# A change to a kernel

A Trainium2 kernel in Tile for eight cores. Each change is traced through the code before it is run; then its result is given, and at the end why.

## The inputs

From the reference program:

~~~python
D_MODEL = 1024
BATCH = 1
SEQ = 512
DEPTH = 1
DILATED_GROUPS = ((128, 1), (512, 4), (2048, 16))
N_ATT_GROUPS = 3
ATT_HEADS_PER_GROUP = 4
ATT_HEAD_DIM = 128
ATT_WIDTH = N_ATT_GROUPS * ATT_HEADS_PER_GROUP * ATT_HEAD_DIM
ATT_OUT_WIDTH = ATT_HEADS_PER_GROUP * ATT_HEAD_DIM
ATT_Q_BLOCK = 128
ROPE_THETA = 500000.0
ROPE_DIMS = ATT_HEAD_DIM // 4
MLSTM_HEADS = 4
MLSTM_WIDTH = D_MODEL
MLSTM_HEAD_DIM = MLSTM_WIDTH // MLSTM_HEADS
MLSTM_CHUNK = 64
CONV_WIDTH = 4
D_FF = ((8 * D_MODEL // 3 + 127) // 128) * 128
RMS_EPS = 1e-6
COL_SIZES = (ATT_WIDTH, ATT_WIDTH, ATT_WIDTH, 2 * MLSTM_WIDTH, MLSTM_WIDTH, MLSTM_WIDTH,
             MLSTM_HEADS, MLSTM_HEADS, D_MODEL, D_MODEL)
IN_WIDTH = 3 * ATT_WIDTH + 4 * MLSTM_WIDTH + 2 * MLSTM_HEADS + 2 * D_MODEL
kernel_name = 'hybrid_dilated_attn_mlstm_macaron_block'
_drawn_inputs = setup_float32
def setup_float32(seed: int = 0) -> dict:
    key = jax.random.key(0)
    ks = jax.random.split(key, 24)
    f32 = jnp.float32
    def dense(k, fan_in, shape):
        return jax.random.normal(k, (DEPTH,) + shape, f32) * (fan_in ** -0.5)
    def gain(k, n):
        return 1.0 + 0.05 * jax.random.normal(k, (DEPTH, n), f32)
    return {
        'x': jax.random.normal(ks[0], (BATCH, SEQ, D_MODEL), f32),
        'ffn1_pre_g': gain(ks[1], D_MODEL),
        'ffn1_w_gate': dense(ks[2], D_MODEL, (D_MODEL, D_FF)),
        'ffn1_w_up': dense(ks[3], D_MODEL, (D_MODEL, D_FF)),
        'ffn1_w_down': dense(ks[4], D_FF, (D_FF, D_MODEL)),
        'ffn1_post_g': gain(ks[5], D_MODEL),
        'mix_pre_g': gain(ks[6], D_MODEL),
        'w_in': dense(ks[7], D_MODEL, (D_MODEL, IN_WIDTH)),
        'conv_w': dense(ks[8], CONV_WIDTH, (CONV_WIDTH, 2 * MLSTM_WIDTH)),
        'conv_b': 0.01 * jax.random.normal(ks[9], (DEPTH, 2 * MLSTM_WIDTH), f32),
        'mlstm_i_bias': 0.1 * jax.random.normal(ks[10], (DEPTH, MLSTM_HEADS), f32),
        'mlstm_f_bias': jnp.linspace(3.0, 6.0, MLSTM_HEADS, dtype=f32)[None, :]
                        + 0.1 * jax.random.normal(ks[11], (DEPTH, MLSTM_HEADS), f32),
        'mlstm_head_g': gain(ks[12], MLSTM_WIDTH),
        'w_att_branch': dense(ks[13], ATT_OUT_WIDTH, (ATT_OUT_WIDTH, D_MODEL)),
        'w_mlstm_branch': dense(ks[14], MLSTM_WIDTH, (MLSTM_WIDTH, D_MODEL)),
        'w_out': dense(ks[15], D_MODEL, (D_MODEL, D_MODEL)),
        'mix_post_g': gain(ks[16], D_MODEL),
        'ffn2_pre_g': gain(ks[17], D_MODEL),
        'ffn2_w_gate': dense(ks[18], D_MODEL, (D_MODEL, D_FF)),
        'ffn2_w_up': dense(ks[19], D_MODEL, (D_MODEL, D_FF)),
        'ffn2_w_down': dense(ks[20], D_FF, (D_FF, D_MODEL)),
        'ffn2_post_g': gain(ks[21], D_MODEL),
    }
def setup_float32(seed=0):
    import zlib
    import numpy as np
    out = dict(_drawn_inputs(seed))
    spreads = {}
    factors = {'conv_b': 8.0, 'mlstm_i_bias': 200.0, 'ffn2_post_g': 3.476}
    for name, (base, spread) in spreads.items():
        noise = np.random.default_rng([zlib.crc32(name.encode()), seed]).standard_normal(out[name].shape)
        drawn = base * np.exp(spread * noise) if base else spread * noise
        out[name] = __import__('jax').numpy.asarray(drawn.astype(out[name].dtype))
    for name, factor in factors.items():
        out[name] = (out[name] * factor).astype(out[name].dtype)
    return out
def setup_inputs():
    return {k: jnp.asarray(v).astype(jnp.bfloat16) for k, v in setup_float32(0).items()}
~~~

## The kernel

This version passes the check below.

~~~python
import math
import numpy as np
import ml_dtypes
import concourse.bass as bass
from concourse import mybir
BF = mybir.dt.bfloat16
F32 = mybir.dt.float32
I32 = mybir.dt.int32
AF = mybir.ActivationFunctionType
OP = mybir.AluOpType
AX = mybir.AxisListType
RG = [list(range(8))]
EPS = 1e-6
W8 = ("core_a", "core_b", "hbm")
HT = 256
NEG = -1e9
C2 = 0.140625
def input_shard_spec():
    spec = {}
    for f in ("ffn1", "ffn2"):
        spec[f + "_w_gate"] = (None, None, W8)
        spec[f + "_w_up"] = (None, None, W8)
        spec[f + "_w_down"] = (None, W8, None)
    spec["w_att_branch"] = (None, None, W8)
    spec["w_mlstm_branch"] = (None, None, W8)
    spec["w_out"] = (None, W8, None)
    return spec
def _consts():
    p = np.arange(128)[:, None]
    ident = np.eye(128, dtype=np.float32)
    masks = []
    for width, window, dil in ((256, 128, 1), (512, 512, 4), (512, 2048, 16)):
        s_rel = np.arange(width)[None, :] - (width - 128)
        dist = p - s_rel
        ok = (dist >= 0) & (dist % dil == 0) & (dist <= window)
        masks.append(np.where(ok, 0.0, NEG))
    half = 16
    inv = 500000.0 ** (-(np.arange(half, dtype=np.float64) * 2.0 / 32))
    ang = np.arange(512)[None, :] * inv[:, None]
    cos = np.concatenate([np.cos(ang), np.cos(ang)], 0)
    sin = np.concatenate([np.sin(ang), np.sin(ang)], 0)
    rot = np.zeros((32, 32))
    for i in range(16):
        rot[16 + i, i] = -1.0
        rot[i, 16 + i] = 1.0
    cb = np.concatenate([ident] + masks, 1).astype(ml_dtypes.bfloat16)
    cr = np.concatenate([cos, sin, rot], 1).astype(ml_dtypes.bfloat16)
    big = np.where(p > np.arange(128)[None, :], 1e30, 0.0)
    cf = np.concatenate([ident, big], 1).astype(np.float32)
    return cb, cf, cr
class Weaver:
    def __init__(self):
        self.clock = 0.0
        self.done = set()
    def run(self, *streams):
        live = []
        for prio, (name, gen, deps) in enumerate(streams):
            live.append([prio, name, gen, deps, self.clock])
        while live:
            best = None
            for st in live:
                if not all(d in self.done for d in st[3]):
                    continue
                key = (max(st[4], self.clock), st[0])
                if best is None or key < best[0]:
                    best = (key, st)
            assert best is not None, [st[1] for st in live]
            st = best[1]
            self.clock = max(self.clock, st[4])
            try:
                y = next(st[2])
            except StopIteration:
                self.done.add(st[1])
                for o in live:
                    if st[1] in o[3]:
                        o[4] = max(o[4], self.clock)
                live.remove(st)
                continue
            if isinstance(y, tuple):
                st[4] = self.clock + y[1]
            else:
                self.clock += y
                st[4] = self.clock
def kernel(tc, ins, outs):
    nc = tc.nc
    out = outs[0][0]
    x = ins["x"][0]
    pid = nc.partition_id()
    par = pid % 2
    hd = pid // 2
    cb_np, cf_np, cr_np = _consts()
    cb_d = nc.inline_tensor(cb_np, name="cbconst")
    cr_d = nc.inline_tensor(cr_np, name="crconst")
    cf_d = nc.inline_tensor(cf_np, name="cfconst")
    with tc.sbuf_pool(name="wt", bufs=1) as wp, tc.sbuf_pool(name="wk", bufs=2) as kp, \
            tc.psum_pool(name="ps", bufs=8) as pp:
        def bank(shape, dt=F32):
            return pp.tile(shape, dt, name="bk", tag="bk")
        early = tc.sbuf_pool(name="early", bufs=2)
        ep = early.__enter__()
        xr = ep.tile([128, 4, 1024], BF, name="xr", bufs=1)
        cb = wp.tile([128, cb_np.shape[1]], BF, name="cb")
        cr = wp.tile([32, cr_np.shape[1]], BF, name="cr")
        cf = wp.tile([128, 256], F32, name="cf")
        gr = wp.tile([48, 128], BF, name="gr")
        g1 = wp.tile([8, 128], BF, name="g1")
        gr2 = wp.tile([18, 128], BF, name="gr2")
        cbr = wp.tile([1, 4, 128], BF, name="cbr")
        own = wp.tile([64, 1024], BF, name="own")
        ifb = wp.tile([128, 2], BF, name="ifb")
        wT = wp.tile([128, 8, 6, 128], BF, name="wT")
        wV = wp.tile([128, 8, 3, 128], BF, name="wV")
        wG = wp.tile([128, 8, 2, 128], BF, name="wG")
        wa = wp.tile([128, 4, 128], BF, name="wa")
        wm = wp.tile([128, 8, 128], BF, name="wm")
        wo = wp.tile([128, 1024], BF, name="wo")
        def vec(nm):
            return ins[nm][0].rearrange("(a c) -> a c", c=128)
        def ffn_tiles(f):
            wg = wp.tile([128, 8, 352], BF, name=f + "g", tag="wg")
            wu = wp.tile([128, 8, 352], BF, name=f + "u", tag="wu")
            wd = wp.tile([128, 3, 1024], BF, name=f + "d", tag="wd")
            return wg, wu, wd
        def load_w(f, nm, t):
            for k in (0, 4):
                nc.sync.dma_start(out=t[:, k:k + 4], in_=ins[f + nm][0].rearrange("(k p) c -> p k c", p=128)[:, k:k + 4])
        def load_dn(f, t):
            ds = ins[f + "_w_down"][0]
            nc.sync.dma_start(out=t[2][:, 0:2], in_=ds[0:256, :].rearrange("(k p) c -> p k c", p=128))
            nc.sync.dma_start(out=t[2][:96, 2], in_=ds[256:352, :])
        def gate(dst, src):
            nc.vector.tensor_copy(dst, src)
        w1 = ffn_tiles("ffn1")
        win = ins["w_in"][0].rearrange("(k p) c -> p k c", p=128)
        e1 = hd * 128 + hd * par * 128
        a_off = [0, 1536, 512, 2048, 1024, 2560]
        m_off = [4608, 4736, 5632, 5760, 7680, 7808]
        def load_x(a):
            nc.sync.dma_start(out=xr[:, a], in_=x[a * 128:(a + 1) * 128, :])
        nc.sync.dma_start(out=xr[:, 0], in_=x[0:128, :])
        nc.scalar.dma_start(out=xr[:, 1], in_=x[128:256, :])
        nc.scalar.dma_start(out=cb[:, 0:128], in_=cb_d[:, 0:128])
        nc.scalar.dma_start(out=g1[:], in_=vec("ffn1_pre_g"))
        load_w("ffn1", "_w_gate", w1[0])
        load_w("ffn1", "_w_up", w1[1])
        load_dn("ffn1", w1)
        nc.sync.dma_start(out=xr[:, 2:4], in_=x[256:512, :].rearrange("(a p) d -> p a d", p=128))
        for h in range(2):
            nc.gpsimd.dma_start(out=own[32 * h:32 * h + 32, :], in_=x[bass.ds(pid * 32 + 256 * h, 32), :])
        for i, nm in enumerate(("ffn1_pre_g", "ffn1_post_g", "mix_pre_g", "mix_post_g", "ffn2_pre_g", "ffn2_post_g")):
            nc.sync.dma_start(out=gr[8 * i:8 * i + 8, :], in_=vec(nm))
        for j in range(6):
            nc.sync.dma_start(out=wT[:, :, j], in_=win[:, :, bass.ds(e1 + par * (m_off[j] - a_off[j]) + a_off[j], 128)])
        nc.gpsimd.dma_start(out=gr2[0:2, :], in_=ins["mlstm_head_g"][0, bass.ds(hd * 256, 256)].rearrange("(a c) -> a c", c=128))
        for i in range(2):
            nc.gpsimd.dma_start(out=gr2[2 + 8 * i:10 + 8 * i, :], in_=ins["conv_w"][0, :, bass.ds(hd * 256 + 1024 * i, 256)].rearrange("j (a c) -> j a c", c=128))
        def load_V(src):
            nc.gpsimd.tensor_copy(wV[0:1, 0, 0, 0:1], src)
            for j in range(2):
                nc.sync.dma_start(out=wV[:, :, j], in_=win[:, :, bass.ds(e1 + par * (6656 + 128 * j - 3072 - 512 * j) + 3072 + 512 * j, 128)])
            for i, nm in enumerate(("mlstm_i_bias", "mlstm_f_bias")):
                nc.sync.dma_start(out=ifb[:, i:i + 1], in_=ins[nm][0:1, bass.ds(hd, 1)].to_broadcast([128, 1]))
            nc.sync.dma_start(out=cf[:], in_=cf_d[:, :])
            nc.sync.dma_start(out=wV[:, :, 2], in_=win[:, :, bass.ds(hd * 128 - hd * par * 127 + par * (8704 - 4096) + 4096, 128)])
        def load_mid(src):
            gate(cb[0:1, 128:129], src)
            nc.sync.dma_start(out=cb[:, 128:], in_=cb_d[:, 128:])
            nc.sync.dma_start(out=cr[:], in_=cr_d[:, :])
            for i in range(2):
                nc.sync.dma_start(out=cbr[0:1, 2 * i:2 * i + 2, :].rearrange("p a c -> p (a c)"), in_=ins["conv_b"][0:1, bass.ds(hd * 256 + 1024 * i, 256)])
        def load_G(src):
            nc.gpsimd.tensor_copy(wG[0:1, 0, 0, 0:1], src)
            for j in range(2):
                nc.sync.dma_start(out=wG[:, :, j], in_=win[:, :, bass.ds(pid * 128 + 8712 + 1024 * j, 128)])
            nc.sync.dma_start(out=wa[:], in_=ins["w_att_branch"][0].rearrange("(k p) c -> p k c", p=128))
        def load_F(src):
            w2 = ffn_tiles("ffn2")
            gate(wm[0:1, 0, 0:1], src)
            nc.sync.dma_start(out=wm[:], in_=ins["w_mlstm_branch"][0].rearrange("(k p) c -> p k c", p=128))
            nc.sync.dma_start(out=wo[:], in_=ins["w_out"][0])
            gate(w2[0][0:1, 0, 0:1], src)
            load_w("ffn2", "_w_gate", w2[0])
            load_w("ffn2", "_w_up", w2[1])
            load_dn("ffn2", w2)
            box["w2"] = w2
        ident = cb[:, 0:128]
        mask = [cb[:, 128:384], cb[:, 384:896], cb[:, 896:1408]]
        cosT = cr[:, 0:512]
        sinT = cr[:, 512:1024]
        rotM = cr[:, 1024:1056]
        identf = cf[:, 0:128]
        bigm = cf[:, 128:256]
        epsc = wp.tile([128, 1], F32, name="epsc")
        nc.vector.memset(epsc[:], EPS)
        ones = wp.tile([128, 128], BF, name="ones")
        nc.vector.memset(ones[:], 1.0)
        one1 = wp.tile([128, 1], F32, name="one1")
        nc.vector.memset(one1[:], 1.0)
        onesf = wp.tile([128, HT], F32, name="onesf")
        nc.vector.memset(onesf[:], 1.0)
        onesb = wp.tile([1, HT], BF, name="onesb")
        nc.vector.memset(onesb[:], 1.0)
        gT1 = wp.tile([128, 8], F32, name="gT1")
        def rsqrt(v, n, dt=F32, p=128):
            y = kp.tile([p, n], F32, name=f"rsy{n}")
            t = kp.tile([p, n], F32, name=f"rst{n}")
            o = kp.tile([p, n], dt, name=f"rso{n}")
            nc.vector.tensor_scalar(y[:].bitcast(I32), v[:].bitcast(I32), -0.5, 1597463007.0, op0=OP.mult, op1=OP.add)
            nc.vector.tensor_tensor(t[:], y[:], y[:], op=OP.mult)
            nc.vector.scalar_tensor_tensor(t[:], t[:], 0.375, v[:], op0=OP.mult, op1=OP.mult)
            nc.vector.scalar_tensor_tensor(t[:], t[:], -1.25, t[:], op0=OP.add, op1=OP.mult)
            nc.vector.scalar_tensor_tensor(o[:], t[:], 0.703125, y[:], op0=OP.add, op1=OP.mult)
            return o
        hx = ep.tile([128, 8, 512], BF, name="hx", bufs=1)
        W = Weaver()
        def pre_x(a):
            junk = ep.tile([128, 1024], BF, name="junk")
            ss = kp.tile([128, 1], F32, name="ss")
            if a % 2 == 0:
                nc.scalar.activation(junk[:], xr[:, a], AF.Square, accum_out=ss[:])
            else:
                nc.vector.scalar_tensor_tensor(junk[:], xr[:, a], 1.0, xr[:, a], op0=OP.mult, op1=OP.mult, accum_out=ss[:])
            yield ("w", 1.2)
            rt = kp.tile([128, 1], F32, name="rt")
            nc.scalar.activation(rt[:], ss[:], AF.Sqrt, bias=epsc[:], scale=1.0 / 1024)
            rr = kp.tile([128, 1], F32, name="rr")
            nc.vector.reciprocal(rr[:], rt[:])
            dx = kp.tile([128, 128], BF, name="dx")
            nc.vector.tensor_scalar(dx[:], ident, rr[:], None, op0=OP.mult)
            yield ("w", 0.8)
            yield from spread(a, dx)
        def setup_g1():
            yield ("w", 1.5)
            pg = bank([128, 8], BF)
            nc.tensor.transpose(pg[:], g1[:], cb[0:8, 0:8])
            nc.vector.tensor_copy(gT1[:], pg[:])
        def pre_x2():
            yield ("w", 3.0)
            v = kp.tile([128, 2], F32, name="ssv")
            for a in (2, 3):
                junk = ep.tile([128, 1024], BF, name="junk")
                nc.vector.scalar_tensor_tensor(junk[:], xr[:, a], 1.0, xr[:, a], op0=OP.mult, op1=OP.mult, accum_out=v[:, a - 2:a - 1])
                yield ("w", 1.2)
            nc.vector.tensor_scalar(v[:], v[:], C2 / 1024, C2 * EPS, op0=OP.mult, op1=OP.add)
            r = rsqrt(v, 2)
            yield ("w", 1.2)
            for a in (2, 3):
                dx = kp.tile([128, 128], BF, name="dx")
                nc.vector.tensor_scalar(dx[:], ident, r[:, a - 2:a - 1], None, op0=OP.mult)
                yield ("w", 0.4)
                yield from spread(a, dx)
        def spread(a, dx):
            for q in range(2):
                pt = bank([128, 4, 128])
                for j in range(4):
                    d = 4 * q + j
                    nc.tensor.matmul(pt[:, j], lhsT=xr[:, a, 128 * d:128 * d + 128], rhs=dx[:], start=True, stop=True)
                hq = hx[:, 4 * q:4 * q + 4, 128 * a:128 * a + 128]
                if q == 0:
                    nc.vector.tensor_tensor(hq, pt[:], gT1[:, 0:4].unsqueeze(2).to_broadcast([128, 4, 128]), op=OP.mult)
                else:
                    for j in range(4):
                        nc.scalar.activation(hq[:, j], pt[:, j], AF.Copy, scale=gT1[:, 4 + j:5 + j])
                yield 0.43
            yield ("w", 1.0)
        gT = wp.tile([128, 48], F32, name="gT")
        xs = [wp.tile([128, 8, 32], F32, name=f"xs{h}") for h in range(2)]
        def gcol(i):
            return gT[:, 8 * i:8 * i + 8]
        def setup_own():
            yield ("w", 9.0)
            pg = bank([128, 48], BF)
            nc.tensor.transpose(pg[:], gr[:], cb[0:48, 0:48])
            nc.vector.tensor_copy(gT[:], pg[:])
            po = bank([128, 8, 64], BF)
            for d in range(8):
                nc.tensor.transpose(po[:, d], own[:, 128 * d:128 * d + 128], cb[0:64, 0:64])
            for h in range(2):
                nc.vector.tensor_copy(xs[h][:], po[:, :, 32 * h:32 * h + 32])
            yield 0.5
        def exchange(dst, src, kind, pat, stream):
            with tc.collective(replica_groups=RG, shared_outs=[dst], sems=1, stream=stream) as cc:
                (recv,) = cc.sems
                inc = cc.remote_dma_broadcast_einops(dst, src, remote_sem=recv, **{kind: pat})
                cc.wait_inc(recv, inc, acquire=[dst])
        def a2a(nm, src, h, q):
            rcv = kp.tile([128, 8, 128], BF, name=f"{nm}{q}", tag=f"rcv{q}")
            exchange(rcv[:], src[:].rearrange("p s d f -> p s (d f)"), "rearrange", "R P S F -> S P R F", f"s{h}{q}")
            return rcv
        def srcs(nm):
            return [kp.tile([128, 8, 4, 32], BF, name=f"{nm}{q}", tag=f"src{q}") for q in range(2)]
        def evict_part(i, src, ps, sc=None):
            o = src[i // 2][:, :, 2 * (i % 2):2 * (i % 2) + 2, :].rearrange("p s d f -> p d s f")
            v = ps[:].rearrange("p d (s f) -> p d s f", f=32)
            if i % 2 == 0:
                nc.scalar.activation(o, v, AF.Copy, scale=sc or 1.0)
            elif sc:
                nc.vector.tensor_scalar(o, v, sc, None, op0=OP.mult)
            else:
                nc.vector.tensor_copy(o, v)
        MS = ((0, 128), (128, 128), (256, 96))
        def ffn(nm, h, rhs, w, box, hook=None, lat=3.5):
            wg, wu, wd = w()
            act = kp.tile([128, 3, HT], BF, name=nm + "act", tag="act")
            for m, (o, sz) in enumerate(MS):
                ps = bank([128, 2, HT])
                for j, ww in ((0, wg), (1, wu)):
                    for k in range(8):
                        nc.tensor.matmul(ps[:sz, j], lhsT=ww[:, k, o:o + sz], rhs=rhs(k), start=k == 0, stop=k == 7)
                        if k == 3 or (k == 7 and j == 0):
                            yield 0.52
                sg = kp.tile([128, HT], BF, name="sg")
                nc.scalar.activation(sg[:sz], ps[:sz, 0], AF.Silu)
                nc.vector.tensor_tensor(act[:sz, m], ps[:sz, 1], sg[:sz], op=OP.mult)
                yield 0.52
            yield ("w", 0.7)
            src = srcs(nm + "src")
            box[nm] = []
            for i in range(4):
                ps = bank([128, 2, HT])
                for j in range(2):
                    d = 2 * i + j
                    for m, (o, sz) in enumerate(MS):
                        nc.tensor.matmul(ps[:, j], lhsT=wd[:sz, m, 128 * d:128 * d + 128], rhs=act[:sz, m], start=m == 0, stop=m == 2)
                evict_part(i, src, ps)
                if i % 2 == 1:
                    box[nm].append(a2a(nm + "rcv", src[i // 2], h, i // 2))
                yield 0.8
            if hook:
                hook(box[nm][0][0:1, 0, 0:1])
            yield ("w", lat)
        def bc(ap2):
            return ap2.unsqueeze(1).to_broadcast([128, 8, 32])
        def sumsq(sq):
            ps = bank([128, 32])
            for d in range(8):
                nc.tensor.matmul(ps[:], lhsT=ones[:], rhs=sq[:, d], start=d == 0, stop=d == 7)
            v = kp.tile([128, 32], F32, name="nv")
            nc.vector.tensor_scalar(v[:], ps[:], C2 / 1024, C2 * EPS, op0=OP.mult, op1=OP.add)
            return rsqrt(v, 32)
        def total(ps, rcv):
            for q in range(2):
                for r in range(8):
                    nc.tensor.matmul(ps[:, 4 * q:4 * q + 4], lhsT=ident, rhs=rcv[q][:, r].rearrange("p (d f) -> p d f", f=32), start=r == 0, stop=r == 7)
        def post_norm(h, rcv, gi, half):
            ps = bank([128, 8, 32])
            total(ps, rcv)
            sq = kp.tile([128, 8, 32], BF, name="nsq")
            nc.scalar.activation(sq[:], ps[:], AF.Square)
            u = kp.tile([128, 8, 32], F32, name="nu")
            nc.vector.scalar_tensor_tensor(u[:], ps[:], half, gcol(gi).unsqueeze(2).to_broadcast([128, 8, 32]), op0=OP.mult, op1=OP.mult)
            yield 1.05
            yield ("w", 0.6)
            rr = sumsq(sq)
            nc.vector.tensor_tensor(u[:], u[:], bc(rr[:]), op=OP.mult)
            nc.vector.tensor_tensor(xs[h][:], xs[h][:], u[:], op=OP.add)
            yield 0.2
        def pre_norm(nm, h, gi, box, hook=None):
            sq = kp.tile([128, 8, 32], BF, name="psq")
            nc.scalar.activation(sq[:], xs[h][:], AF.Square)
            u = kp.tile([128, 8, 32], F32, name="pu")
            nc.vector.tensor_tensor(u[:], xs[h][:], gcol(gi).unsqueeze(2).to_broadcast([128, 8, 32]), op=OP.mult)
            W.done.add(nm + "psq")
            yield ("w", 2.2)
            rr = sumsq(sq)
            hl = kp.tile([128, 8, 32], BF, name=nm + "hl", tag="hl")
            nc.vector.tensor_tensor(hl[:], u[:], bc(rr[:]), op=OP.mult)
            ev = kp.tile([128, 8, 8, 32], BF, name=nm + "ev", tag="ev")
            exchange(ev[:], hl[:], "repeat", "R p d f -> S p d R f", f"s{h}")
            box[nm] = ev
            if hook:
                hook(hl[0:1, 0, 0:1])
            yield 0.2
            yield ("w", 3.8)
        box = {}
        def norm1(h, hook):
            yield from post_norm(h, box[f"f1{h}"], 1, 0.5)
            yield from pre_norm(f"m{h}", h, 2, box, hook)
        gT2 = wp.tile([128, 18], F32, name="gT2")
        hg = wp.tile([128, 2], F32, name="hg")
        dg = wp.tile([128, 16, 128], BF, name="dg")
        def setup_conv():
            yield ("w", 8.0)
            pg = bank([128, 18], BF)
            nc.tensor.transpose(pg[:], gr2[:], cb[0:18, 0:18])
            nc.vector.tensor_copy(gT2[:], pg[:])
            nc.vector.tensor_scalar(hg[:], gT2[:, 0:2], 8.0, None, op0=OP.mult)
            yield 0.1
            for i in range(4):
                for j in range(4):
                    c = 2 + 8 * (i // 2) + 2 * j + (i % 2)
                    nc.gpsimd.tensor_scalar(dg[:, 4 * i + j], ident, gT2[:, c:c + 1], None, op0=OP.mult)
                yield ("w", 1.0)
        raw = wp.tile([128, 6, 4 + 512], BF, name="raw")
        nc.vector.memset(raw[:, :, 0:4], 0.0)
        vt = wp.tile([128, 4, 384], BF, name="vt")
        iff = wp.tile([128, 4, 8], F32, name="iff")
        sgt = [wp.tile([128, 2, HT], BF, name=f"sgt{h}") for h in range(2)]
        def proj_v(h):
            ev = box[f"m{h}"]
            for b in range(2):
                ps = bank([128, 384])
                for k in range(8):
                    nc.tensor.matmul(ps[:], lhsT=ev[:, k, 4 * b:4 * b + 4, :].rearrange("p r f -> p (r f)"), rhs=wV[:, k], start=k == 0, stop=k == 7)
                    if k == 3:
                        yield 0.8
                nc.vector.tensor_copy(iff[:, 2 * h + b], ps[:, 256:264])
                nc.vector.tensor_copy(vt[:, 2 * h + b], ps[:])
                yield 0.8
        def proj_t(h):
            ev = box[f"m{h}"]
            for i in range(3):
                ps = bank([128, 2, HT])
                for j in range(2):
                    for k in range(8):
                        nc.tensor.matmul(ps[:, j], lhsT=wT[:, k, 2 * i + j], rhs=ev[:, k], start=k == 0, stop=k == 7)
                        if k == 3 or (k == 7 and j == 0):
                            yield 0.52
                o = raw[:, 2 * i:2 * i + 2, 4 + HT * h:4 + HT * h + HT]
                if i % 2 == 0:
                    nc.scalar.activation(o, ps[:], AF.Copy)
                else:
                    nc.vector.tensor_copy(o, ps[:])
                W.done.add(f"T{h}_{i}")
                yield 0.52
            yield ("w", 0.7)
        def proj_g(h):
            ev = box[f"m{h}"]
            ps = bank([128, 2, HT])
            for j in range(2):
                for k in range(8):
                    nc.tensor.matmul(ps[:, j], lhsT=wG[:, k, j], rhs=ev[:, k], start=k == 0, stop=k == 7)
                    if k == 3 or (k == 7 and j == 0):
                        yield 0.52
            nc.scalar.activation(sgt[h][:], ps[:], AF.Tanh, scale=0.5)
            yield 0.52
        mo = [wp.tile([128, 2, HT], BF, name=f"mo{h}") for h in range(2)]
        SC = 128.0 ** -0.5
        for h in range(2):
            nc.gpsimd.memset(mo[h][:, 1], 0.0)
        def rope(h, j, lat=0.0):
            sl = slice(4 + HT * h, 4 + HT * h + HT)
            cs = cosT[:, HT * h:HT * h + HT].unsqueeze(1).to_broadcast([32, 2, HT])
            sn = sinT[:, HT * h:HT * h + HT].unsqueeze(1).to_broadcast([32, 2, HT])
            rw = raw[0:32, 2 * j:2 * j + 2, sl]
            yield ("w", lat)
            t1 = kp.tile([32, 2, HT], BF, name="rt1")
            nc.vector.tensor_tensor(t1[:], rw, cs, op=OP.mult)
            ps = bank([128, 2, HT])
            nc.tensor.matmul(ps[:32], lhsT=rotM, rhs=rw, start=True, stop=True)
            t2 = kp.tile([32, 2, HT], BF, name="rt2")
            nc.vector.tensor_tensor(t2[:], ps[:32], sn, op=OP.mult)
            nc.vector.tensor_tensor(rw, t1[:], t2[:], op=OP.add)
            yield 0.27
            yield ("w", 1.2)
        def attn_block(h, b):
            yield from attn_a(h, b)
            yield from attn_b(h, b)
        soft = {}
        def attn_a(h, b):
            m3 = kp.tile([128, 3], F32, name="m3")
            l3 = wp.tile([128, 3], F32, name=f"l3_{b}", tag=f"l3{b % 2}")
            nb = kp.tile([128, 1], F32, name="nb")
            sps, info = [], []
            for g in range(3):
                b0 = max(0, b - 1) if g == 0 else 0
                n = (b + 1 - b0) * 128
                ps = bank([128, 512])
                nc.tensor.matmul(ps[:, :n], lhsT=raw[:, 2 * g, 4 + 128 * b:4 + 128 * b + 128], rhs=raw[:, 2 * g + 1, 4 + 128 * b0:4 + 128 * b0 + n], start=True, stop=False)
                w = 256 if g == 0 else 512
                nc.tensor.matmul(ps[:, :n], lhsT=ident, rhs=mask[g][:, w - n:w], start=False, stop=True)
                nc.vector.tensor_reduce(m3[:, g:g + 1], ps[:, :n], axis=AX.X, op=OP.max)
                sps.append(ps)
                info.append((b0, n))
                yield n / 512 * 0.52
            nc.vector.tensor_reduce(nb[:], m3[:], axis=AX.X, op=OP.max, negate=True)
            nc.vector.tensor_scalar(nb[:], nb[:], SC, None, op0=OP.mult)
            pr = wp.tile([128, 10, 128], BF, name=f"pr_{b}", tag=f"pr{b % 2}")
            chunks = []
            for g in range(3):
                b0, n = info[g]
                c0 = len(chunks)
                nc.scalar.activation(pr[:, c0:c0 + n // 128].rearrange("p c f -> p (c f)"), sps[g][:, :n], AF.Exp, bias=nb[:], scale=SC, accum_out=l3[:, g:g + 1])
                chunks += [(g, b0 + i) for i in range(n // 128)]
            soft[b] = pr, l3, chunks
            yield ("w", 0.8 + len(chunks) * 0.15 + 0.6)
        def attn_b(h, b):
            pr, l3, chunks = soft[b]
            rl = kp.tile([128, 1], F32, name="rl")
            nc.vector.tensor_reduce(rl[:], l3[:], axis=AX.X, op=OP.add)
            nc.vector.reciprocal(rl[:], rl[:])
            dl = kp.tile([128, 128], BF, name="dl")
            nc.vector.tensor_scalar(dl[:], ident, rl[:], None, op0=OP.mult)
            yield ("w", 0.6)
            pT = kp.tile([128, 10, 128], BF, name="pT")
            for c0 in range(0, len(chunks), 4):
                n = min(4, len(chunks) - c0)
                ps = bank([128, 4, 128])
                for i in range(n):
                    nc.tensor.matmul(ps[:, i], lhsT=pr[:, c0 + i], rhs=dl[:], start=True, stop=True)
                if (c0 // 4) % 2 == 0:
                    nc.scalar.activation(pT[:, c0:c0 + n], ps[:, :n], AF.Copy)
                else:
                    nc.vector.tensor_copy(pT[:, c0:c0 + n], ps[:, :n])
                yield n * 0.07
            yield ("w", 0.7)
            op = bank([128, 128])
            for i, (g, kb) in enumerate(chunks):
                nc.tensor.matmul(op[:], lhsT=vt[:, kb, 128 * g:128 * g + 128], rhs=pT[:, i], start=i == 0, stop=i == len(chunks) - 1)
            nc.vector.tensor_copy(mo[h][:, 0, 128 * (b - 2 * h):128 * (b - 2 * h) + 128], op[:])
            yield len(chunks) * 0.07
        qk = wp.tile([128, 4, 512], BF, name="qk")
        Fb = wp.tile([128, 512], F32, name="Fb")
        Mb = wp.tile([128, 512], F32, name="Mb")
        acol = wp.tile([128, 4], F32, name="acol")
        ml = {}
        def mconv(h):
            t0 = HT * h
            sl = slice(t0, t0 + HT)
            for i in range(2):
                ps = bank([128, 2, HT])
                for jj in range(2):
                    t = 2 * i + jj
                    nc.tensor.matmul(ps[:, jj], lhsT=cbr[0:1, t], rhs=onesb[:], start=True, stop=False)
                    for j in range(4):
                        nc.tensor.matmul(ps[:, jj], lhsT=dg[:, 4 * t + j], rhs=raw[:, t, 1 + t0 + j:1 + t0 + j + HT], start=False, stop=j == 3)
                th = kp.tile([128, 2, HT], F32, name="th", bufs=1)
                nc.scalar.activation(th[:], ps[:], AF.Tanh, scale=0.5)
                nc.vector.scalar_tensor_tensor(qk[:, 2 * i:2 * i + 2, sl], th[:], 1.0, ps[:], op0=OP.add, op1=OP.mult)
                yield 1.3
            yield ("w", 1.4)
        def mgate_a(h):
            gi = wp.tile([128, 2], F32, name=f"gi{h}")
            nc.vector.tensor_scalar(gi[:], iff[:, 2 * h:2 * h + 2, 0], ifb[:, 0:1], None, op0=OP.add)
            gf = wp.tile([128, 2], F32, name=f"gf{h}")
            nc.vector.tensor_scalar(gf[:], iff[:, 2 * h:2 * h + 2, 4], ifb[:, 1:2], None, op0=OP.add)
            ab = wp.tile([128, 2], F32, name=f"ab{h}")
            nc.scalar.activation(ab[:], gf[:], AF.Abs)
            nc.scalar.activation(ab[:], ab[:], AF.Exp, scale=-1.0)
            nc.scalar.activation(ab[:], ab[:], AF.Ln, bias=one1[:])
            ml[h] = gi, gf, ab
            yield ("w", 4.0)
        def mgate(h):
            t0 = HT * h
            sl = slice(t0, t0 + HT)
            gi, gf, ab = ml[h]
            lf = kp.tile([128, 2], F32, name="lf")
            nc.vector.scalar_tensor_tensor(lf[:], gf[:], 0.0, ab[:], op0=OP.min, op1=OP.subtract)
            ps = bank([128, 2, HT])
            for kd, col in ((0, lf), (1, gi)):
                for j in range(2):
                    nc.tensor.matmul(ps[:, kd, 128 * j:128 * j + 128], lhsT=col[:, j:j + 1].to_broadcast([128, 128]), rhs=identf, start=True, stop=True)
            nc.vector.tensor_tensor_scan(Fb[:, sl], onesf[:], ps[:, 0], 0.0 if h == 0 else Fb[:, t0 - 1:t0], op0=OP.mult, op1=OP.add)
            A = kp.tile([128, HT], F32, name="A")
            nc.vector.tensor_tensor(A[:], ps[:, 1], Fb[:, sl], op=OP.subtract)
            nc.vector.tensor_tensor_scan(Mb[:, sl], A[:], A[:], 0.0 if h == 0 else Mb[:, t0 - 1:t0], op0=OP.max, op1=OP.max)
            nm = kp.tile([128, HT], F32, name="nm")
            nc.vector.scalar_tensor_tensor(nm[:], Fb[:, sl], -1.0, Mb[:, sl], op0=OP.mult, op1=OP.subtract)
            nc.vector.tensor_scalar(nm[:], nm[:], 40.0, None, op0=OP.min)
            Md = wp.tile([128, 2, 128], F32, name=f"Md{h}")
            nc.vector.tensor_tensor(Md[:], Mb[:, sl].rearrange("p (a b) -> p a b", a=2), bigm.unsqueeze(1).to_broadcast([128, 2, 128]), op=OP.add)
            yield 1.0
            yield ("w", 2.4)
            pc = bank([128, 4])
            for j in range(2):
                nc.tensor.matmul(pc[:, j:j + 1], lhsT=A[0:1, 128 * j:128 * j + 128], rhs=one1[0:1], start=True, stop=True)
            for j in range(2):
                nc.tensor.matmul(pc[:, 2 + j:3 + j], lhsT=nm[0:1, 128 * j:128 * j + 128], rhs=one1[0:1], start=True, stop=True)
            nc.vector.tensor_copy(acol[:, 2 * h:2 * h + 2], pc[:, 0:2])
            G = wp.tile([128, 2], F32, name=f"G{h}")
            nc.scalar.activation(G[:], pc[:, 2:4], AF.Exp, scale=2.0)
            ml[h] = G, Md
            yield 0.5
        def mogate(h):
            t0 = HT * h
            og = wp.tile([128, 2, HT], F32, name=f"og{h}")
            nc.scalar.activation(og[:], raw[:, 4:6, 4 + t0:4 + t0 + HT], AF.Tanh, scale=0.5)
            for v in range(2):
                nc.vector.tensor_scalar(og[:, v], og[:, v], 1.0, hg[:, v:v + 1], op0=OP.add, op1=OP.mult)
            ml["og", h] = og
            yield ("w", 0.1)
        def mmain(h):
            t0 = HT * h
            sl = slice(t0, t0 + HT)
            og, (G, Md) = ml["og", h], ml[h]
            wTl = wp.tile([128, 4, HT], BF, name="wTl", tag="wTl")
            ml[h] = og, G, wTl
            for s in range(2 * h + 2):
                E = kp.tile([128, HT], F32, name="E")
                lo = 128 if s == 2 * h + 1 else 0
                if s < 2 * h:
                    nc.scalar.activation(E[:], Mb[:, sl], AF.Exp, bias=acol[:, s:s + 1], scale=-1.0)
                else:
                    j = s - 2 * h
                    nc.scalar.activation(E[:, 128 * j:128 * j + 128], Md[:, j], AF.Exp, bias=acol[:, s:s + 1], scale=-1.0)
                    if j == 0:
                        nc.scalar.activation(E[:, 128:], Mb[:, t0 + 128:t0 + 256], AF.Exp, bias=acol[:, s:s + 1], scale=-1.0)
                sp = bank([128, HT])
                for d in range(2):
                    nc.tensor.matmul(sp[:, lo:], lhsT=qk[:, 2 + d, 128 * s:128 * s + 128], rhs=qk[:, d, t0 + lo:t0 + HT], start=d == 0, stop=d == 1)
                nc.vector.scalar_tensor_tensor(wTl[:, s, lo:], sp[:, lo:], 1.0 / 64, E[:, lo:], op0=OP.mult, op1=OP.mult)
                yield 0.27
            yield ("w", 0.8)
        def mnum(h):
            og, G, wTl = ml[h]
            pn = bank([128, 2, HT])
            ns = 2 * h + 2
            for v in range(2):
                for s in range(ns):
                    lo = 128 if s == ns - 1 else 0
                    nc.tensor.matmul(pn[:, v, lo:], lhsT=vt[:, s, 128 * v:128 * v + 128], rhs=wTl[:, s, lo:], start=s == 0, stop=s == ns - 1)
            nums = kp.tile([128, 2, HT], F32, name="nums", bufs=1)
            nsq = kp.tile([128, 2, HT], BF, name="nsq2")
            nc.scalar.activation(nsq[:], pn[:], AF.Square, scale=0.375)
            nc.vector.tensor_tensor(nums[:], pn[:], og[:], op=OP.mult)
            yield ns * 0.26
            yield ("w", 0.5)
            pd = bank([128, 4])
            for j in range(2):
                for s in range(2 * h + j + 1):
                    nc.tensor.matmul(pd[:, j:j + 1], lhsT=wTl[:, s, 128 * j:128 * j + 128], rhs=ones[:, 0:1], start=s == 0, stop=s == 2 * h + j)
            for j in range(2):
                for v in range(2):
                    nc.tensor.matmul(pd[:, 2 + j:3 + j], lhsT=nsq[:, v, 128 * j:128 * j + 128], rhs=ones[:, 0:1], start=v == 0, stop=v == 1)
            dm = kp.tile([128, 2], F32, name="dm")
            nc.vector.tensor_copy(dm[:], pd[:, 0:2])
            nc.vector.tensor_tensor(dm[:], dm[:], dm[:], op=OP.mult)
            nc.vector.tensor_tensor(dm[:], dm[:], G[:], op=OP.max)
            s2 = kp.tile([128, 2], F32, name="s2")
            nc.vector.scalar_tensor_tensor(s2[:], dm[:], C2 * 256 * EPS, pd[:, 2:4], op0=OP.mult, op1=OP.add)
            s2 = rsqrt(s2, 2, BF)
            yield 0.4
            yield ("w", 1.8)
            pr = bank([128, 2, 128])
            for j in range(2):
                nc.tensor.matmul(pr[:, j], lhsT=s2[:, j:j + 1].to_broadcast([128, 128]), rhs=ident, start=True, stop=True)
            nc.vector.tensor_tensor(mo[h][:], nums[:], pr[:].rearrange("p a b -> p (a b)").unsqueeze(1).to_broadcast([128, 2, HT]), op=OP.mult)
            yield 0.54
        def gather_mix(h):
            mx = wp.tile([128, 8, 2, HT], BF, name=f"mx{h}")
            exchange(mx[:].rearrange("p r a f -> p r (a f)"), mo[h][:].rearrange("p a f -> p (a f)"), "repeat", "R p f -> S p R f", f"s{h}")
            return mx
        def branch(h, src, lat=4.5):
            mx = box[f"mx{h}"]
            yield ("w", lat)
            ps = bank([128, 2, HT])
            for i in range(4):
                nc.tensor.matmul(ps[:, 0], lhsT=wa[:, i], rhs=mx[:, 2 * i, 0], start=i == 0, stop=i == 3)
            for i in range(8):
                nc.tensor.matmul(ps[:, 1], lhsT=wm[:, i], rhs=mx[:, 2 * (i // 2) + 1, i % 2], start=i == 0, stop=i == 7)
            yield 1.6
            t = kp.tile([128, 2, HT], BF, name="brt")
            nc.vector.scalar_tensor_tensor(t[:], sgt[h][:], 1.0, ps[:], op0=OP.add, op1=OP.mult)
            mg = kp.tile([128, HT], BF, name="mg")
            nc.vector.tensor_tensor(mg[:], t[:, 0], t[:, 1], op=OP.add)
            yield ("w", 0.8)
            for i in range(4):
                ps = bank([128, 2, HT])
                for j in range(2):
                    d = 2 * i + j
                    nc.tensor.matmul(ps[:, j], lhsT=wo[:, 128 * d:128 * d + 128], rhs=mg[:], start=True, stop=True)
                evict_part(i, src, ps, 0.5)
                if h == 1 and i % 2 == 1:
                    box["y1"].append(a2a("yrcv1", src[i // 2], 1, i // 2))
                yield 0.27
        def ysrc(h):
            return srcs(f"ysrc{h}")
        def finish_mix(h, lat):
            yield ("w", lat)
            yield from post_norm(h, box[f"y{h}"], 3, 1.0)
            yield from pre_norm(f"n{h}", h, 4, box)
        def tail(h):
            xT = lp.tile([32, 1024], F32, name="xT")
            for q in range(2):
                pt = bank([32, 4, 128])
                for j in range(4):
                    nc.tensor.matmul(pt[:, j], lhsT=xs[h][:, 4 * q + j], rhs=identf, start=True, stop=True)
                nc.scalar.activation(xT[:, 512 * q:512 * q + 512], pt[:].rearrange("p d f -> p (d f)"), AF.Copy)
                yield 1.05
            yield ("w", 1.8)
            ps = bank([128, 8, 32])
            total(ps, box[f"f2{h}"])
            sq = kp.tile([128, 8, 32], BF, name="nsq")
            nc.scalar.activation(sq[:], ps[:], AF.Square)
            u = kp.tile([128, 8, 32], BF, name="xb")
            nc.vector.scalar_tensor_tensor(u[:], ps[:], 0.5, gcol(5).unsqueeze(2).to_broadcast([128, 8, 32]), op0=OP.mult, op1=OP.mult)
            yield 1.05
            yield ("w", 0.5)
            pv = bank([32, 1])
            for d in range(8):
                nc.tensor.matmul(pv[:], lhsT=sq[:, d], rhs=ones[:, 0:1], start=d == 0, stop=d == 7)
            v = kp.tile([32, 1], F32, name="tv")
            nc.vector.tensor_scalar(v[:], pv[:], C2 / 1024, C2 * EPS, op0=OP.mult, op1=OP.add)
            rr = rsqrt(v, 1, p=32)
            pt = bank([32, 8, 128], BF)
            for d in range(8):
                nc.tensor.transpose(pt[:, d], u[:, d], ident)
            pf = pt[:].rearrange("p d f -> p (d f)")
            ot = kp.tile([32, 1024], BF, name="ot")
            yield 0.8
            for q in range(2):
                c = slice(512 * q, 512 * q + 512)
                nc.vector.scalar_tensor_tensor(ot[:, c], pf[:, c], rr[:], xT[:, c], op0=OP.mult, op1=OP.add)
                oe = lp.tile([32, 8, 512], BF, name=f"oe{h}{q}", tag=f"oe{q}")
                exchange(oe[:], ot[:, c], "repeat", "R p f -> S p R f", f"s{h}{q}")
                nc.sync.dma_start(out=out[HT * h:HT * h + HT, c].rearrange("(r f) d -> f r d", f=32), in_=oe[:])
            yield ("w", 0.5)
        def delayed(us, gen):
            yield ("w", us)
            yield from gen
        def fork(even, odd, streams):
            c0 = W.clock
            d0 = set(W.done)
            with tc.If(par == 0) as cmp:
                W.run(*even(), *streams())
            c1 = W.clock
            W.clock, W.done = c0, d0
            with cmp.Else():
                W.run(*odd(), *streams())
            W.clock = max(W.clock, c1)
        sched = tc.manual_schedule(engines={mybir.EngineType.PE, mybir.EngineType.Activation, mybir.EngineType.DVE, mybir.EngineType.Pool, mybir.EngineType.SP})
        sched.__enter__()
        dm0 = kp.tile([128, 1], F32, name="dm0")
        nc.scalar.activation(dm0[:], epsc[:], AF.Sqrt)
        W.run(
            ("pre0", pre_x(0), ()),
            ("pre1", pre_x(1), ()),
            ("g1", setup_g1(), ()),
            ("pre2", pre_x2(), ("pre0", "pre1")),
            ("own", setup_own(), ()),
            ("conv", setup_conv(), ("pre0", "pre1")),
            ("n10", norm1(0, load_mid), ("f10", "own")),
            ("n11", norm1(1, load_F), ("f11",)),
            ("f10", ffn("f10", 0, lambda k: hx[:, k, 0:HT], lambda: w1, box, load_V), ("pre0", "pre1")),
            ("f11", ffn("f11", 1, lambda k: hx[:, k, HT:2 * HT], lambda: w1, box, load_G), ("pre2",)),
            ("mga0", mgate_a(0), ("V0", "m1psq")),
            ("V0", proj_v(0), ("n10",)),
            ("T0", proj_t(0), ("V0",)),
            ("G0", proj_g(0), ("T0",)),
        )
        early.__exit__(None, None, None)
        late = tc.sbuf_pool(name="late", bufs=1, reuse_waits="tile")
        lp = late.__enter__()
        fork(
            lambda: (*((f"rope0{j}", rope(0, j), ()) for j in range(3)),
                     ("at0", attn_block(0, 0), ("rope00", "rope01", "rope02")), ("at1", attn_block(0, 1), ("rope00", "rope01", "rope02")),
                     *((f"rope1{j}", rope(1, j, 0.8), (f"T1_{j}",)) for j in range(3))),
            lambda: (("mgate0", mgate(0), ()), ("mconv0", mconv(0), ()), ("mog0", mogate(0), ("mconv0",)),
                     ("mmain0", mmain(0), ("mog0", "mgate0")), ("mnum0", mnum(0), ("mmain0",)),
                     ("mga1", mgate_a(1), ("V1", "mmain0")), ("mgate1", mgate(1), ("mga1", "mnum0"))),
            lambda: (("V1", proj_v(1), ()), ("T1", proj_t(1), ())),
        )
        box["mx0"] = gather_mix(0)
        ys0 = ysrc(0)
        fork(
            lambda: (("b0", branch(0, ys0), ()), ("at2a", attn_a(1, 2), ()), ("at2b", attn_b(1, 2), ("at2a",)),
                     ("at3a", attn_a(1, 3), ())),
            lambda: (("b0", branch(0, ys0), ()), ("mconv1", mconv(1), ()),
                     ("mog1", mogate(1), ("mconv1",)), ("mmain1", mmain(1), ("mog1",))),
            lambda: (),
        )
        box["y0"] = [a2a("yrcv0", ys0[q], 0, q) for q in range(2)]
        fork(
            lambda: (("at3", attn_b(1, 3), ()),),
            lambda: (("mnum1", mnum(1), ()),),
            lambda: (("G1", proj_g(1), ()),),
        )
        box["mx1"] = gather_mix(1)
        ys1 = ysrc(1)
        box["y1"] = []
        W.run(
            ("fm0", finish_mix(0, 1.0), ()),
            ("b1", branch(1, ys1, 6.0), ()),
            ("fm1", finish_mix(1, 3.5), ("b1",)),
            ("f20", ffn("f20", 0, lambda k: box["n0"][:, k], lambda: box["w2"], box, lat=0.1), ("fm0",)),
            ("t0", tail(0), ("f20",)),
            ("f21", ffn("f21", 1, lambda k: box["n1"][:, k], lambda: box["w2"], box, lat=0.1), ("fm1",)),
            ("t1", tail(1), ("f21",)),
        )
        sched.__exit__(None, None, None)
        late.__exit__(None, None, None)
~~~

## The check

Each version is built for the chip and then run in the instruction-level simulator with its race detector on. The run must end, and the outputs must be finite and agree with the reference within bounds. A version can fail by a data race, a semaphore race, a deadlock, NaN or inf, wrong values, a read of memory that it has not written, or a refusal by the build. The simulator fills memory that was never written with NaN and refuses most reads of bytes that still belong to an earlier tile. Tile gives a tile its slot at its first write; tiles of one tag take their slots in the order in which the code first writes them, while other ready work may be reordered; a deadlock over slots is found when the kernel is built.

## Change 1, to the kernel above

~~~diff
--- before.py
+++ after.py
@@ -138,8 +138,8 @@
         def load_x(a):
             nc.sync.dma_start(out=xr[:, a], in_=x[a * 128:(a + 1) * 128, :])
         nc.sync.dma_start(out=xr[:, 0], in_=x[0:128, :])
+        nc.scalar.dma_start(out=cb[:, 0:128], in_=cb_d[:, 0:128])
         nc.scalar.dma_start(out=xr[:, 1], in_=x[128:256, :])
-        nc.scalar.dma_start(out=cb[:, 0:128], in_=cb_d[:, 0:128])
         nc.scalar.dma_start(out=g1[:], in_=vec("ffn1_pre_g"))
         load_w("ffn1", "_w_gate", w1[0])
         load_w("ffn1", "_w_up", w1[1])
@@ -230,25 +230,29 @@
             yield ("w", 0.8)
             yield from spread(a, dx)
         def setup_g1():
-            yield ("w", 1.5)
+            yield ("w", 2.2)
             pg = bank([128, 8], BF)
             nc.tensor.transpose(pg[:], g1[:], cb[0:8, 0:8])
             nc.vector.tensor_copy(gT1[:], pg[:])
         def pre_x2():
             yield ("w", 3.0)
             v = kp.tile([128, 2], F32, name="ssv")
-            for a in (2, 3):
-                junk = ep.tile([128, 1024], BF, name="junk")
-                nc.vector.scalar_tensor_tensor(junk[:], xr[:, a], 1.0, xr[:, a], op0=OP.mult, op1=OP.mult, accum_out=v[:, a - 2:a - 1])
-                yield ("w", 1.2)
+            junk = ep.tile([128, 1024], BF, name="junk")
+            nc.vector.scalar_tensor_tensor(junk[:], xr[:, 2], 1.0, xr[:, 2], op0=OP.mult, op1=OP.mult, accum_out=v[:, 0:1])
+            junk = ep.tile([128, 1024], BF, name="junk")
+            nc.scalar.activation(junk[:], xr[:, 3], AF.Square, accum_out=v[:, 1:2])
+            yield ("w", 1.3)
             nc.vector.tensor_scalar(v[:], v[:], C2 / 1024, C2 * EPS, op0=OP.mult, op1=OP.add)
             r = rsqrt(v, 2)
             yield ("w", 1.2)
+            dxs = []
             for a in (2, 3):
                 dx = kp.tile([128, 128], BF, name="dx")
                 nc.vector.tensor_scalar(dx[:], ident, r[:, a - 2:a - 1], None, op0=OP.mult)
-                yield ("w", 0.4)
-                yield from spread(a, dx)
+                dxs.append(dx)
+            yield ("w", 0.4)
+            for a in (2, 3):
+                yield from spread(a, dxs[a - 2])
         def spread(a, dx):
             for q in range(2):
                 pt = bank([128, 4, 128])
@@ -268,7 +272,7 @@
         def gcol(i):
             return gT[:, 8 * i:8 * i + 8]
         def setup_own():
-            yield ("w", 9.0)
+            yield ("w", 13.5)
             pg = bank([128, 48], BF)
             nc.tensor.transpose(pg[:], gr[:], cb[0:48, 0:48])
             nc.vector.tensor_copy(gT[:], pg[:])
@@ -380,7 +384,7 @@
         hg = wp.tile([128, 2], F32, name="hg")
         dg = wp.tile([128, 16, 128], BF, name="dg")
         def setup_conv():
-            yield ("w", 8.0)
+            yield ("w", 6.0)
             pg = bank([128, 18], BF)
             nc.tensor.transpose(pg[:], gr2[:], cb[0:18, 0:18])
             nc.vector.tensor_copy(gT2[:], pg[:])
@@ -634,20 +638,23 @@
             pr = bank([128, 2, 128])
             for j in range(2):
                 nc.tensor.matmul(pr[:, j], lhsT=s2[:, j:j + 1].to_broadcast([128, 128]), rhs=ident, start=True, stop=True)
-            nc.vector.tensor_tensor(mo[h][:], nums[:], pr[:].rearrange("p a b -> p (a b)").unsqueeze(1).to_broadcast([128, 2, HT]), op=OP.mult)
+            for v in range(2):
+                nc.vector.tensor_tensor(mo[h][:, v], nums[:, v], pr[:].rearrange("p a b -> p (a b)"), op=OP.mult)
             yield 0.54
         def gather_mix(h):
-            mx = wp.tile([128, 8, 2, HT], BF, name=f"mx{h}")
-            exchange(mx[:].rearrange("p r a f -> p r (a f)"), mo[h][:].rearrange("p a f -> p (a f)"), "repeat", "R p f -> S p R f", f"s{h}")
+            mx = [wp.tile([128, 8, HT], BF, name=f"mx{h}{a}") for a in range(2)]
+            for a in range(2):
+                exchange(mx[a][:], mo[h][:, a], "repeat", "R p f -> S p R f", f"s{h}{a}")
             return mx
         def branch(h, src, lat=4.5):
             mx = box[f"mx{h}"]
             yield ("w", lat)
             ps = bank([128, 2, HT])
             for i in range(4):
-                nc.tensor.matmul(ps[:, 0], lhsT=wa[:, i], rhs=mx[:, 2 * i, 0], start=i == 0, stop=i == 3)
-            for i in range(8):
-                nc.tensor.matmul(ps[:, 1], lhsT=wm[:, i], rhs=mx[:, 2 * (i // 2) + 1, i % 2], start=i == 0, stop=i == 7)
+                nc.tensor.matmul(ps[:, 0], lhsT=wa[:, i], rhs=mx[0][:, 2 * i], start=i == 0, stop=i == 3)
+            for a in range(2):
+                for i in range(4):
+                    nc.tensor.matmul(ps[:, 1], lhsT=wm[:, 2 * i + a], rhs=mx[a][:, 2 * i + 1], start=a + i == 0, stop=a + i == 4)
             yield 1.6
             t = kp.tile([128, 2, HT], BF, name="brt")
             nc.vector.scalar_tensor_tensor(t[:], sgt[h][:], 1.0, ps[:], op0=OP.add, op1=OP.mult)
@@ -744,34 +751,30 @@
         fork(
             lambda: (*((f"rope0{j}", rope(0, j), ()) for j in range(3)),
                      ("at0", attn_block(0, 0), ("rope00", "rope01", "rope02")), ("at1", attn_block(0, 1), ("rope00", "rope01", "rope02")),
-                     *((f"rope1{j}", rope(1, j, 0.8), (f"T1_{j}",)) for j in range(3))),
+                     *((f"rope1{j}", rope(1, j, 0.8), (f"T1_{j}",)) for j in range(3)),
+                     ("at2a", attn_a(1, 2), ("rope10", "rope11", "rope12"))),
             lambda: (("mgate0", mgate(0), ()), ("mconv0", mconv(0), ()), ("mog0", mogate(0), ("mconv0",)),
                      ("mmain0", mmain(0), ("mog0", "mgate0")), ("mnum0", mnum(0), ("mmain0",)),
-                     ("mga1", mgate_a(1), ("V1", "mmain0")), ("mgate1", mgate(1), ("mga1", "mnum0"))),
+                     ("mga1", mgate_a(1), ("V1", "mmain0")), ("mgate1", mgate(1), ("mga1", "mnum0")),
+                     ("mconv1", delayed(0.7, mconv(1)), ("T1_1",)), ("mog1", delayed(0.7, mogate(1)), ("T1_2",))),
             lambda: (("V1", proj_v(1), ()), ("T1", proj_t(1), ())),
         )
         box["mx0"] = gather_mix(0)
         ys0 = ysrc(0)
         fork(
-            lambda: (("b0", branch(0, ys0), ()), ("at2a", attn_a(1, 2), ()), ("at2b", attn_b(1, 2), ("at2a",)),
-                     ("at3a", attn_a(1, 3), ())),
-            lambda: (("b0", branch(0, ys0), ()), ("mconv1", mconv(1), ()),
-                     ("mog1", mogate(1), ("mconv1",)), ("mmain1", mmain(1), ("mog1",))),
-            lambda: (),
+            lambda: (("b0", branch(0, ys0, 0.0), ()), ("at2b", attn_b(1, 2), ()),
+                     ("at3a", attn_a(1, 3), ()), ("at3b", attn_b(1, 3), ("at3a",))),
+            lambda: (("b0", branch(0, ys0, 0.0), ()), ("mmain1", mmain(1), ()), ("mnum1", mnum(1), ("mmain1",))),
+            lambda: (("G1", proj_g(1), ()),),
         )
         box["y0"] = [a2a("yrcv0", ys0[q], 0, q) for q in range(2)]
-        fork(
-            lambda: (("at3", attn_b(1, 3), ()),),
-            lambda: (("mnum1", mnum(1), ()),),
-            lambda: (("G1", proj_g(1), ()),),
-        )
         box["mx1"] = gather_mix(1)
         ys1 = ysrc(1)
         box["y1"] = []
         W.run(
             ("fm0", finish_mix(0, 1.0), ()),
             ("b1", branch(1, ys1, 6.0), ()),
-            ("fm1", finish_mix(1, 3.5), ("b1",)),
+            ("fm1", finish_mix(1, 2.4), ("b1",)),
             ("f20", ffn("f20", 0, lambda k: box["n0"][:, k], lambda: box["w2"], box, lat=0.1), ("fm0",)),
             ("t0", tail(0), ("f20",)),
             ("f21", ffn("f21", 1, lambda k: box["n1"][:, k], lambda: box["w2"], box, lat=0.1), ("fm1",)),
~~~

### Trace

1. The hunks, in order.
 - Load order: the `cb[:, 0:128]` DMA moves ahead of `xr[:, 1]` on the scalar queue.
 - `setup_g1`: wait 1.5 becomes 2.2; it writes `gT1`.
 - `pre_x2`: the second sum of squares moves to ScalarE; two `junk`, one `ssv`, and two `dx` live at once.
 - `setup_own`: 9.0 becomes 13.5 (`gT`, `xs`). `setup_conv`: 8.0 becomes 6.0 (`gT2`, `hg`, `dg`).
 - `mnum`: one multiply into `mo[h]` becomes two.
 - `gather_mix`: one `mx{h}` tile of [128,8,2,256] becomes two of [128,8,256], on streams `s{h}0` and `s{h}1`.
 - `branch`: new indices into `mx`, `wm`, and new start/stop.
 - Forks: `at2a`, `mconv1`, `mog1` move to fork 1; `at3b`, `mnum1`, `G1` move to fork 2; fork 3 goes; `fm1` latency 3.5 becomes 2.4.

2. Load order. Both DMAs write disjoint tiles and Tile makes the semaphores. `ident` still has its writer, `cb[:, 0:128]`, before every reader in the code. Nothing is lost.

3. `setup_g1`. The `yield ("w", t)` values are more than hints: `Weaver.run` uses them to pick which generator emits next, so they fix program order. Is `gT1` still written before it is read? The writer is `nc.vector.tensor_copy(gT1[:], pg[:])`, the only one. The readers are in `spread`: `gT1[:, 0:4]...` in the `tensor_tensor` for q == 0 and `scale=gT1[:, 4 + j:5 + j]` for q == 1. Streams `pre0`, `pre1`, `g1` have priorities 0, 1, 2, all with deps `()`. By hand, with key `(max(st[4], clock), prio)`:
 - clock 0: `pre0` yields w 1.2, next time 1.2; `pre1` the same; `g1` yields w 2.2, next time 2.2; `own` goes to 13.5.
 - clock 1.2: `pre0` emits Sqrt, reciprocal, `dx`, yields w 0.8, next time 2.0; `pre1` likewise 2.0.
 - Candidates now: `pre0` (2.0, 0), `pre1` (2.0, 1), `g1` (2.2, 2). The minimum is `pre0`.
 - clock 2.0: `pre0` enters `spread(0, dx)`, q = 0, emits four matmuls and the `tensor_tensor` that reads `gT1[:, 0:4]`. It yields 0.43, clock 2.43.
 - Candidates: `pre0` (2.43, 0), `pre1` (2.43, 1), `g1` (2.43, 2). `pre0` wins again and emits q = 1, reading `gT1[:, 4:8]`; clock 2.86, then w 1.0 to 3.86.
 - `pre1` (2.86, 1) beats `g1` (2.86, 2): its q = 0 to 3.29, q = 1 to 3.72, then w 1.0 to 4.72.
 - Only now `g1` (3.72, 2) emits the transpose and the copy into `gT1`.

4. Could a dependency repair that order? `("pre0", pre_x(0), ())` and `("pre1", pre_x(1), ())` name no `"g1"`. A tracker that sees the read first and the write second makes a write-after-read edge, which holds the write back. The run is inside `tc.manual_schedule` for PE, Activation, DVE, Pool and SP, and both the q = 0 read and the copy are `nc.vector` instructions, the read earlier. No memset of `gT1` exists, unlike `epsc` or `ones`. With the old value 1.5, `g1` was chosen after clock 1.2 and before 2.0, so the write came first. This suspicion does not close: four reads of `gT1` precede its first write on all cores.

5. `pre_x2`. Are two `dx` plus earlier ones too many for `bufs=2`? `pre2` depends on `pre0` and `pre1`, whose `dx` reads are then all emitted, so two slots serve. `junk` has two slots in `ep`, and each tile has only one write. `accum_out=v[:, 0:1]` and `v[:, 1:2]` are separate columns, both written before the `tensor_scalar` over `v`. Closed.

6. `setup_own` at 13.5: the first reader of `gT` and `xs` is `n10`, with deps `("f10", "own")`. `n11` waits only on `f11`. `f10`'s matmul yields alone are 12 × 0.52 plus 0.7 plus 4 × 0.8, beginning after 4.72, so about 15; `f11`, of lower priority, ends later still. `own` has been emitted by then. `setup_conv` at 6.0 sits in the first `W.run`, which exhausts every stream before the forks read `dg` and `hg`.

7. `mnum` and `gather_mix`. `nums[:, v]` and `pr` flattened are both [128, 256]; `pr` is the one PSUM input, which VectorE may take. The two `mx` tiles hold 2 × 4096 bytes per half, as the old 8192. Source `mo[h][:, a]` is [128, 256] and fits "R p f -> S p R f" into [128, 8, 256]. Even cores' `mo[h][:, 1]` has its `memset`. How `tc.collective` treats a stream internally is not printed; the calls stand outside the forks, in one order on every core.

8. `branch`. Old i = 2·head + a read `mx[:, 2*(i//2)+1, i%2]` with `wm[:, i]`; new `wm[:, 2*i + a]` with `mx[a][:, 2*i + 1]` covers the same eight pairs. `a + i == 0` holds only for (0, 0) and `a + i == 4` only for (1, 3), the last. The `ps[:, 0]` group is finished before `ps[:, 1]` starts in that bank; the Trainium skill's PSUM page says a start clears bits, not data. Closed.

9. Forks. `at2a` writes `pr_2` in tag `pr0` (one slot), held before by `pr_0`. Is `attn_b(0, 0)` emitted first? `at0` has its probabilities at about 4.65 and ends near 8. `at2a` needs all of `rope10` to `rope12`, hence `T1_2`: `T1` starts near 5.2 with twelve slots of 0.52, then rope adds 0.8, 0.27 and 1.2. So `pr_0` is free. `raw` K columns for block 2 have their rotary update. `mconv1` reads `raw` tiles 0 to 3 and waits on `T1_1`; `mog1` reads 4:6 and waits on `T1_2`. `mmain1` finds `ml["og", 1]` and `ml[1] = G, Md` from fork 1; `wTl` is free since `mnum0` ended there. In fork 2 the banks held over yields are three for `at3a`, one for `b0`, one for `G1`, under eight. `mo[1]` is complete before `gather_mix(1)`. Closed.

10. Weighing. The only fault found is step 3, met at the very start and fixed by deterministic emission order, so it does not hang on timing. The first reader consumes `gT1` before anything has written it. The check names that as a read of memory not written; if it were let through, the NaN fill would spread through `hx`, a second description of the same event. The forecast is an unwritten read of `gT1`, in the first `spread`.

Verdict before the run: it reads memory that it has not written, or goes out of bounds (chance of passing: 3 in 100).

### Result

The version read memory that it had not written, or went out of bounds.

~~~text
concourse.bass_interp.WorkerFailure: Worker process crashed during simulation: 1 (exit code 1), 2 (exit code 1), 3 (exit code 1), 4 (exit code 1), 5 (exit code 1), 6 (exit code 1), 7 (exit code 1), 8 (exit code 1)
Worker 1 raised RuntimeError: Attempt to read data for sbuf tensor gT1_170 (id: 30) accessed memory that's uninitialized
(The other workers' errors are in this exception's `raised`, and on stderr.)
~~~

## Trying a fix

Step 3 found it: the uninitialized sbuf tensor `gT1_170` is `gT1`, read in `spread` before `setup_g1` writes it. A repair must emit `g1` before clock 2.0; a wait of 1.9 does so, and retains most of the added delay.

~~~diff
--- before.py
+++ after.py
@@ -231,5 +231,5 @@
             yield from spread(a, dx)
         def setup_g1():
-            yield ("w", 2.2)
+            yield ("w", 1.9)
             pg = bank([128, 8], BF)
             nc.tensor.transpose(pg[:], g1[:], cb[0:8, 0:8])
~~~

After both `dx` writes at clock 1.2, `g1` at 1.9 is chosen before `pre0` and `pre1` at 2.0, so the copy into `gT1` precedes every read. `setup_g1` adds no clock cost, so all later emission keeps the order that already built; only one bank tile moves earlier. The remaining risk is a fault in the split gathers or the moved fork streams, hidden by the early stop; retracing them found none. Chance of passing: 88 in 100.

The patched version passed the check.

The pass confirms that the earlier `g1` pick gives `gT1` its write in time; the other hunks were not tested alone, and the patched version was not run on a chip. It cures the fault, giving up 0.3 of the 0.7 added wait. "must emit `g1` before clock 2.0" is too strong: a dependency on `g1` that holds back `spread` would also do. No such dependency is declared, so the order still rests on yield values.

## Why change 1 failed

The deciding rule comes from the code and the check: in this kernel stream order is program order, and what an instruction such as those in `spread` reads of a tile must be written earlier in it. Before the change, `yield ("w", 1.5)` made `g1` due before the streams due at 2.0, and that alone protected the kernel. From the code, a chip would be harmed too: `hx` for blocks 0 and 1 would be scaled by leftover SBUF bytes (not run).

The trace in hindsight. The forecast was right, and by the true cause. Step 3 decided it: its clocks 1.2, 2.0, 2.43, 2.86, 3.29 and 3.72 recount correctly, and step 4 rightly finds no dependency on `g1`.

Step 4 is false in "four reads of `gT1` precede its first write". Four halves of `spread`, two per block, precede it, but each q == 0 half has one reading instruction and each q == 1 half has four, so ten instructions read it.

The patched version keeps the other hunks, so its pass supports the closures of steps 2 and 5 to 9 in the simulator; step 7 left the unprinted stream handling of `tc.collective` open, and the pass shows only that the check accepts it. No second fault showed.

To carry over. When a yield time changes in a generator that a clock-driven weaver orders, replay the picks, ties included, and check that what each instruction reads of a tile is still written by an instruction emitted before it, unless a declared stream dependency or a direct call fixes that order.
